# A change to a kernel

A Trainium2 kernel in raw Bass. Each change is traced through the code before it is run; then its result is given, and at the end why.

## The inputs

From the reference program:

~~~python
D_MODEL = 1024
BATCH = 1
SEQ = 256
DEPTH = 2
GRID_W = 64
CTX_LEN = 256
EPS = 1e-6
ROPE_BASE = 10000.0
QBLK = 128
HEAD_DIM = 64
SWA_HEADS = 4
SWA_KV_HEADS = 2
WINDOW = 128
DIFF_HEADS = 4
DIFF_QK_DIM = 32
DIFF_V_DIM = 64
MLA_HEADS = 4
MLA_Q_RANK = 192
MLA_KV_RANK = 128
MLA_NOPE = 64
MLA_ROPE = 32
MLA_V = 64
GDN_HEADS = 4
GDN_DK = 64
GDN_DV = 64
GDN_CONV = 5
GDN_CHUNK = 64
GDN_QKV = 2 * GDN_HEADS * GDN_DK + GDN_HEADS * GDN_DV
N_EXPERTS = 64
N_GROUPS = 8
TOPK_GROUPS = 4
TOP_K = 6
EXPERT_FF = 256
SHARED_FF = 256
ROUTED_SCALE = 2.5
MOE_BLOCK = 128
IN_SPLITS = (
    SWA_HEADS * HEAD_DIM,
    SWA_KV_HEADS * HEAD_DIM,
    SWA_KV_HEADS * HEAD_DIM,
    DIFF_HEADS * 2 * DIFF_QK_DIM,
    DIFF_HEADS * 2 * DIFF_QK_DIM,
    DIFF_HEADS * DIFF_V_DIM,
    MLA_Q_RANK,
    MLA_KV_RANK,
    MLA_ROPE,
    GDN_QKV,
    GDN_HEADS * GDN_DV,
    GDN_HEADS,
    GDN_HEADS,
    GDN_HEADS,
    GDN_HEADS,
)
IN_WIDTH = sum(IN_SPLITS)
~~~

The reference program's inputs, by name, type and shape:

~~~text
x: float32 [1, 256, 1024]
c: float32 [1, 1024]
ctx: float32 [1, 256, 1024]
c_ctx: float32 [1024]
w_ada: float32 [2, 1024, 6144]
b_ada: float32 [2, 6144]
norm1_g: float32 [2, 1024]
norm2_g: float32 [2, 1024]
w_in: float32 [2, 1024, 2672]
w_out: float32 [2, 1024, 1024]
swa_sinks: float32 [2, 4]
diff_lq1: float32 [2, 32]
diff_lk1: float32 [2, 32]
diff_lq2: float32 [2, 32]
diff_lk2: float32 [2, 32]
diff_norm_g: float32 [2, 64]
mla_q_norm_g: float32 [2, 192]
mla_kv_norm_g: float32 [2, 128]
mla_w_uq: float32 [2, 192, 384]
mla_w_ukv: float32 [2, 128, 512]
gdn_conv_w: float32 [2, 5, 768]
gdn_a_log_f: float32 [2, 4]
gdn_a_log_b: float32 [2, 4]
gdn_dt_bias_f: float32 [2, 4]
gdn_dt_bias_b: float32 [2, 4]
gdn_norm_g: float32 [2, 64]
moe_w_router: float32 [2, 1024, 64]
moe_bias: float32 [2, 64]
moe_w_gate: float32 [2, 64, 1024, 256]
moe_w_up: float32 [2, 64, 1024, 256]
moe_w_down: float32 [2, 64, 256, 1024]
shared_w_gate: float32 [2, 1024, 256]
shared_w_up: float32 [2, 1024, 256]
shared_w_down: float32 [2, 256, 1024]
final_norm_g: float32 [1024]
~~~

## The kernel

This version passes the check below. Parts that the changes do not touch are left out, as marked.

~~~python
from contextlib import ExitStack
import math
import numpy as np
import concourse.bass as bass
from concourse import mybir
from concourse.alu_op_type import AluOpType as ALU
ACT = mybir.ActivationFunctionType
AX = mybir.AxisListType
F32 = mybir.dt.float32
I32 = mybir.dt.int32
P = 128
D, KD = 1024, 1024 // P
SEQ = 256
T, NT, NLAT = 512, 4, 2
# ... lines 15 to 41 left out
    assert [count[k] for k in 'WPL'] == [FULL[1], MIDDLE // 2, LIGHT // 4]
# ... lines 43 to 126 left out
class Steps:
# ... lines 128 to 137 left out
    def done(self, engine, step, layer, *at, by=1):
        name = self.name(engine, step, layer)
        self.count[name] = self.count.get(name, 0) + by
        key = (engine, step, layer, *at)
        assert key not in self.seen, key
        self.seen[key] = self.count[name]
        return self.sem(name), by
    def after(self, engine, step, layer, *at):
        name = self.name(engine, step, layer)
        value = self.known[(engine, step, layer, *at)] if self.known else 1
        return self.sem(name), value
LATE = [(0, j, h) for j in range(3, 8) for h in range(2)] + [(1, j, h) for j in range(8) for h in range(2)]
# ... lines 150 to 165 left out
def build(nc, io, out, known):
    with ExitStack() as ctx:
        st = Steps(nc, ctx, known)
        done, after = st.done, st.after
# ... lines 170 to 179 left out
        h_t = sb('h_t', KD * T)
# ... lines 181 to 189 left out
        ARENA = 21296
        arena = sb('arena', ARENA)
        bank = [ctx.enter_context(nc.psum_tensor(f'bank{b}', [P, 512], F32)) for b in range(8)]
        def C(name):
            return cst[:, CO[name][0]:CO[name][1]]
        def area(at, *dims, parts=P, dt=None):
            n = int(np.prod(dims))
            assert at + n <= ARENA, (at, n)
            v = arena[0:parts, at:at + n]
            if dt is not None:
                v = v.bitcast(dt)
            if len(dims) == 2:
                v = v.rearrange("p (a b) -> p a b", b=dims[1])
            if len(dims) == 3:
                v = v.rearrange("p (a b c) -> p a b c", b=dims[1], c=dims[2])
            return v, at + n
        ident, ones = C('ident'), C('ones')
# ... lines 207 to 214 left out
        DZ, at = area(0, NT, 272)
        GP, at_gdn = area(at, 6, 520)
        x_rows, _ = area(at_gdn, NT, D)
        AV, at = area(at_gdn, NT, 128)
        BV, at = area(at, NT, 256)
# ... lines 220 to 229 left out
        QAT, at = area(at_qa, 2, T)
        KAT, at = area(at, T)
        RW, _ = area(at + T, 2, 768)
        DQT, at = area(at, 2, T)
# ... lines 234 to 236 left out
        DKT, at = area(at, 2, T)
        CV, _ = area(at, 6, T)
        PX = [PX3[:, q] for q in range(3)] + [area(at + 512, 512)[0]] + [ring[:, 2 * SLOT + 2048 + 512 * q:2 * SLOT + 2560 + 512 * q] for q in range(4)]
        CQT, at = area(at, 2, T, parts=96)
        CKT, at = area(at, T)
        KV, at = area(at, NT, 512)
        at_kf = at
        KF, at = area(at_kf, NT * 4, 96)
# ... lines 245 to 250 left out
        SM, at = area(at, 512)
        NEGM, at = area(at, NT, 16)
        SUMS, at = area(at, NT, 16)
        RINV, at = area(at, NT, 16)
        ESINK, at = area(at, NT, 4)
        SST, at = area(at, NT, 4)
        GT, _ = area(NT * 272, NT, 768)
        at = at_gdn + 6 * T
        GQ, at = area(at, NT, 512, parts=64)
        GK, at = area(at, NT, 512, parts=64)
        at_w = at + 8 * NT * 8
        GA, at = area(ARENA - 256, NT, 8)
        GG, at = area(at, NT, 8)
        GB, at = area(at, NT, 8)
        GC, at = area(at, NT, 8)
        GN, at = area(at, NT, 8)
        GW, _ = area(at, NT * 8)
        GD, at = area(at, NT, 8)
        EG, at = area(at, NT, 8)
        EKD, at = area(at, NT, 8)
# ... lines 271 to 285 left out
        WK, at = area(0, NT, 6)
        WS, at = area(at, NT)
        VT, at = (arena[0:NE, at:at + T], at + T)
        LST, at = (arena[0:NE, at:at + T], at + T)
        LEFT, at = area(at, 1)
        COLS = NE * (T // CAP + 1)
        KEYS, at = area(at, NE, parts=NE)
        PERM, at = area(at, NE, parts=NE)
        RANKC, at = area(at, 8, parts=NE)
        MASK, at = area(at, NT, NE)
        EID, at = area(at, NE, parts=1, dt=I32)
        TOKF = arena[:, at + 160:at + 160 + N_SETS + 2 * NE]
        CODI, at = (arena[:, at:at + COLS].bitcast(I32), at + COLS)
        TOKI, at = (arena[:, at:at + COLS].bitcast(I32), at + COLS)
        cix, at = (arena[:, at:at + 3].bitcast(I32), at + 3)
        tix, at = (arena[:, at:at + 3].bitcast(I32), at + 3)
        at_sh = at
        HR, _ = area(at_sh, NT, D)
        xg, at = area(at, 3, D)
        SH1, _ = area(at + 2 * T, 2, T)
        SH2, _ = area(at + 4 * T, 2, T)
        xgT, at = area(at, 2, D)
        sg, at = area(at, 2, FF)
        hh, at = area(at, 2, FF)
        hhT, at = area(at, 2, FF)
        extra_at, fifth_at = ARENA - SLOT, ARENA - 2 * SLOT
        assert at <= fifth_at, (at, fifth_at)
        rstd2_s, at = area(fifth_at, T)
        rstd2_t, at = area(at, T)
        LG, at = area(at, NT, 64)
        CH, at = area(at, NT, 64)
        TOP8, at = area(at, NT * 8, 8)
        GSC, at = area(at, NT, 8)
        GT8, at = area(at, NT, 8)
        GIX, at = area(at, NT, 8, dt=I32)
        GIF, at = area(at, NT, 8)
        GMK, at = area(at, NT, 8)
        OHG, at = area(at, NT * 4, 8)
        E8, at = area(at, NT, 8)
        EIX, at = area(at, NT, 8, dt=I32)
        EIF, at = area(at, NT, 8)
        OH, at = area(at, NT * 6, 64)
        OH2, at = area(at, NT * 6, 64)
        VC, at = area(at, NT, 64)
        SCORES, at = area(at, T)
        SHIFT, at = area(at, 2)
        assert at <= extra_at, (at, extra_at)
        NSQ = arena[:, ARENA - KD * T:ARENA].rearrange("p (c t) -> p c t", t=T)
        SQ = arena[:, ARENA - 4 * D:ARENA].rearrange("p (i n) -> p i n", n=D)
# ... lines 335 to 341 stand in the diff
        TOK_MORE = bc[0][:, SEQ:SEQ + 1]
# ... lines 343 to 349 stand in the diff
            return ring[:, q * SLOT:(q + 1) * SLOT]
        def chunk(l, kind, j=0):
            return slot(SLOT_OF[l, kind, j])
# ... lines 353 to 365 left out
        def expert_views(v):
            gu = v[:, 0:2 * KD * FF].rearrange("p (g k n) -> p g k n", g=2, n=FF)
            return gu, v[:, 2 * KD * FF:].rearrange("p (c n) -> p c n", n=D)
# ... lines 369 to 375 left out
        def latent(l):
            return l == DEPTH - 1
        def tiles(l):
            return NLAT if latent(l) else NT
# ... lines 380 to 388 left out
        def keys_alone(l, i):
            return latent(l) and i >= NLAT
# ... lines 391 to 437 left out
        def _(sp):
            def load_chunk(l, kind, j):
                before = BEFORE[l, kind, j]
                if kind == 'router':
                    sp.wait_ge(*after('DVE', 'gdn.end', l))
                elif before:
                    sp.wait_ge(*freed(*before))
                elif l > 0 and (kind, j) != ('in', 3):
                    sp.wait_ge(*after('PE', 'comb.turn', l - 1, SLOT_OF[l, kind, j] + 1))
                elif l > 0:
                    sp.wait_ge(*after('DMA', f'comb{NT - 1}.rows', 0, l - 1))
                    sp.wait_ge(m_sem(l - 1, 'down_done'), len(moe_units(l - 1)))
                v, s = chunk(l, kind, j), st.sem(f'slot{SLOT_OF[l, kind, j]}_loaded')
                def put(dst, src):
                    sp.dma_start(dst, src).then_inc(s, 16)
# ... lines 453 to 486 left out
            def load_expert(l, e, n, gu_sem, dn_sem):
# ... lines 488 to 490 left out
                sp.dma_start(gu[:, 0], w[0].rearrange("(p k) n -> p k n", k=KD)).then_inc(gu_sem, 16)
                sp.dma_start(gu[:, 1], w[1].rearrange("(p k) n -> p k n", k=KD)).then_inc(gu_sem, 16)
                sp.dma_start(dn, w[2].rearrange("(p k) n -> p k n", k=2)).then_inc(dn_sem, 16)
            def load_unit(l, u):
# ... lines 495 to 497 left out
                for m, r in enumerate(unit):
# ... lines 499 to 501 left out
                    else:
                        e = sp.value_load(EID[0:1, r:r + 1], min_val=0, max_val=NE - 1)
                        at_e.append([w[bass.ds(e, 1)].rearrange("o a b -> (o a) b") for w in rows])
                    gu, _ = expert_views(expert_slot(l, n))
                    if n >= SLOTS:
                        sp.wait_ge(m_sem(l, 'up_done'), unit_of(l, n - SLOTS) + 1)
                    elif n == 4:
                        sp.wait_ge(*after('DVE', 'rt.wts', l))
                    elif n > 0:
                        sp.wait_ge(*freed(l, *EXPERT_AFTER[n]))
                    else:
                        sp.wait_ge(*after('DVE', 'gdn.end', l))
                    for g in range(2):
                        sp.dma_start(gu[:, g], at_e[m][g].rearrange("(p k) n -> p k n", k=KD)).then_inc(st.sem(f'gu{n % SLOTS}_loaded'), 16)
                for m, r in enumerate(unit):
                    n = n0 + m
                    _, dn = expert_views(expert_slot(l, n))
                    if n >= SLOTS:
                        sp.wait_ge(m_sem(l, 'down_done'), downs(l, unit_of(l, n - SLOTS) + 1))
                    sp.dma_start(dn, at_e[m][2].rearrange("(p k) n -> p k n", k=2)).then_inc(st.sem(f'dn{n % SLOTS}_loaded'), 16)
            def load_modulation():
                for k in range(len(LATE) - 4, len(LATE)):
                    sp.wait_ge(*after('DMA', f'comb{k % 4}.modulation', 0, k))
                for lw in range(DEPTH):
                    n = 48 - MOD_FROM[lw]
                    src = mod_rows[P * lw:P * lw + P].rearrange("(s r) (m n) -> r m s n", r=32, n=P)
                    for g in range(2):
                        sp.dma_start(MODR[lw][g * n:g * n + n], src[g, MOD_FROM[lw]:48]).then_inc(*done('DMA', 'x.modulation', 0, lw, g, by=16))
            sp.dma_start(cst[:], io['cst'][:, 0:NC]).then_inc(*done('DMA', 'cst.all', 0, by=16))
            for s, name in enumerate(('x', 'ctx')):
                sp.dma_start(x_rows[:, 2 * s:2 * s + 2, :], io[name][0].rearrange("(i p) n -> p i n", p=P)
                             ).then_inc(*done('DMA', 'x.rows', 0, s, by=16))
            load_rows(sp, 0)
            for j in range(3):
                load_chunk(0, 'ada', j)
            for l in range(DEPTH):
                if l > 0:
                    sp.wait_ge(*after('DMA', f'comb{NT - 1}.rows', 0, l - 1))
                    sp.dma_start(TOKENS, io['cst'][:, NC:NC + SEQ]).then_inc(*done('DMA', 'cst.tokens', 0, by=16))
                for lw, kind, j, _ in ring_chunks()[l][3 if l == 0 else 0:]:
                    if (lw, kind) == (0, 'router'):
# ... lines 543 to 549 stand in the diff
                    load_chunk(lw, kind, j)
                sp.wait_ge(*after('DVE', 'rt.ids', l))
                for u in range(len(moe_units(l))):
                    load_unit(l, u)
                n_units, rounds = len(moe_units(l)), len(more_starts(l))
                sp.wait_ge(*after('DVE', 'rt.flag', l))
                with sp.If(sp.value_load(flags[0:1, l:l + 1], min_val=0, max_val=NE * CODES) > 0):
                    with sp.Fori(0, NE) as e:
                        sp.wait_ge(m_sem(l, 'down_done'), downs(l, rounds) * e + downs(l, n_units))
                        load_expert(l, e, 0, m_sem(l, 'more_loaded'), m_sem(l, 'more_loaded'))
                    sp.wait_ge(m_sem(l, 'down_done'), downs(l, NE * rounds + n_units))
        SCAN = {
            'rb': [('Pool', 'scan.cum')], 'kk': [], 'qk': [],
# ... lines 563 to 568 left out
            'm': [('DVE', 'scan.z3'), ('Pool', 'scan.n')], 'mt': [('DVE', 'scan.z3')],
            'x0': [('Pool', 'scan.rk')],
# ... lines 571 to 573 left out
            'qgt': [('Pool', 'scan.qg')],
            'ws0': [('ACT', 'scan.wt')], 'sn0': [('DVE', 'scan.v0'), ('Pool', 'scan.kdec')],
# ... lines 576 to 583 left out
        def skip_scan(l, s, d, name):
            unread = scan_tile(s, d) >= tiles(l)
# ... lines 586 to 687 left out
        def _(pe):
            def mm(o, a, b, first=True, last=True):
                return pe.matmul(o, a, b, start=first, stop=last)
            def tr(o, a):
                return pe.transpose(o, a, ident[0:a.shape[0], 0:a.shape[0]])
            def wait(*step):
                pe.wait_ge(*after(*step))
            def stay_busy(b, n):
                for _ in range(n):
                    mm(bank[b][:], ident, cst[:, 0:512])
            def squares_sum(l, norm, n, sq):
                for c in range(KD):
                    wait('ACT', norm + '.sq', l, c)
                    last = mm(bank[6][:, 0:n], ones, sq[:, c, 0:n], c == 0, c == KD - 1)
                last.then_inc(*done('PE', norm + '.sum', l))
# ... lines 703 to 710 left out
            def turn_modulation(j):
# ... lines 712 to 715 left out
                last.then_inc(*done('PE', 'mod.turn', 0, j))
            def modulate_half(k):
                lw, j, h = LATE[k]
                pe.wait_ge(*loaded(lw, 'half', 2 * j + h))
                if k >= 1:
                    wait('ACT', 'mod.rows', *LATE[k - 1])
                w = kview(chunk(lw, 'half', 2 * j + h), 384)
                for q in range(KD):
# ... lines 724 to 729 stand in the diff
                for strip in range(4):
                    last = mm(o[:, MOD_COLS[lw]:MOD_COLS[lw] + n], MODR[lw][:, strip, :], ident[0:n, 0:n], strip == 0, strip == 3)
                last.then_inc(*done('PE', 'mod.late', lw))
# ... lines 733 to 742 left out
            for l in range(DEPTH):
                n_tok = P * tiles(l)
# ... lines 745 to 748 left out
                if l == 0:
                    for j in range(3):
# ... lines 751 to 753 left out
                        if j == 1:
                            squares_sum(0, 'norm1', T, hT)
# ... lines 756 to 762 stand in the diff
                        wait('ACT', 'conv.silu', l, 3 if half == 0 else 5)
                    else:
# ... lines 765 to 768 left out
                for u in range(UNITS):
                    if u >= 4:
                        wait(evac_engine(u), 'proj.out', l, u - 4)
                    if u < 6:
                        if u == 0:
# ... lines 774 to 782 stand in the diff
                        pi, i = divmod(u - 6, NT)
                        j, a, _, _ = PIECES[pi]
                        if i == 0:
# ... lines 786 to 796 left out
                for k, (src, _, r, _) in enumerate(TR):
                    if k == 0:
                        wait('DVE', 'rope.a.sum', l)
# ... lines 800 to 803 left out
                    if k == 3:
                        wait('DVE', 'rope.b.sum', l)
# ... lines 806 to 809 left out
                    if k == 7:
                        stay_busy(3, 4 if l == 0 else 6)
# ... lines 812 to 835 left out
                for k, (src, _, r, _) in enumerate(TM):
                    if k == 0:
                        wait('ACT', 'up.out', l, 0)
                        stay_busy(6, 2)
                        wait('DVE', 'rope.q.sum', l)
                        wait('ACT', 'up.out', l, 2)
                        wait('DVE', 'up.out', l, 3)
                    if k == 4:
                        wait('Pool', 'kf.rope', l)
# ... lines 845 to 883 left out
                wait('DVE', 'att.y', l, tiles(l) - 1, 1)
# ... lines 885 to 892 left out
                wait('Pool', 'kf.norm', l)
# ... lines 894 to 996 left out
                last.then_inc(*done('PE', 'rt.logits', l, tiles(l) - 1))
# ... lines 998 to 1147 left out
                def start_sum():
                    for i in range(NLAT):
                        for half in range(2):
                            wait('ACT', 'xg.stream', l, i, half)
# ... lines 1152 to 1221 left out
                with pe.If(pe.value_load(flags[0:1, l:l + 1], min_val=0, max_val=NE * CODES) > 0):
                    pe.wait_ge(m_sem(l, 'more_dropped'), (n_tok - CAP) // 8 + latent(l))
                    if latent(l):
                        pe.wait_ge(m_sem(l, 'yy_dve'), 2 * n_units)
                    for k, q in enumerate(starts):
                        last = tr(bank[3 if latent(l) else 6][:, NE * k:NE * k + NE], LST[:, q:q + CAP])
                    last.then_inc(m_sem(l, 'more_turned'), 1)
                    with pe.Fori(0, NE) as e:
                        for k in range(more):
# ... lines 1231 to 1233 left out
                            if latent(l):
# ... lines 1235 to 1252 left out
                            else:
# ... lines 1254 to 1258 left out
                                    last = mm(bank[2][:].rearrange("p (g n) -> p g n", g=2), xgT[:, 0, P * c:P * c + P], gu[:, :, c, :],
                                              c == 0, c == KD - 1)
# ... lines 1261 to 1271 stand in the diff
                    stay_busy(0, 20)
                    wait('Pool', 'xg.diag', l)
                    for i in range(tiles(l)):
                        wait('DVE', 'comb.sum', l, i, 3)
                        if i >= 2:
                            wait('DVE', 'comb.x', l, i - 2, KD - 1)
                        for c in range(KD):
                            o, d = bank[comb_bank(i, c)][:, P * (c % 4):P * (c % 4) + P], slice(P * c, P * c + P)
                            mm(o, YC[:, i % 2, d], ident, True, False)
# ... lines 1281 to 1291 stand in the diff
                dve.wait_ge(*after(*step))
            def copy_out(k, dst, src, factor=1.0):
                if factor == 1.0:
                    return dve.tensor_copy(dst, src)
                return dve.tensor_scalar(dst, src, factor, None, ALU.mult)
            def tt(o, a, b, op=ALU.mult):
                return dve.tensor_tensor(o, a, b, op)
            def stt(o, a, s, b, op0=ALU.mult, op1=ALU.mult):
                return dve.scalar_tensor_tensor(out=o, in0=a, scalar=s, in1=b, op0=op0, op1=op1)
            def bcast(v, *shape):
                return v.unsqueeze(len(v.shape)).broadcast_to(tuple(shape))
            def rope(l, name, v, heads, dim, cos, sin, a, b):
                half = dim // 2
                shape = (P, 2, heads, dim)
                c = cos.rearrange("p (i n) -> p i n", n=dim).unsqueeze(2).broadcast_to(shape)
                s = sin.rearrange("p (i n) -> p i n", n=dim).unsqueeze(2).broadcast_to(shape)
# ... lines 1308 to 1313 left out
                tt(v, a, b, ALU.add).then_inc(*done('DVE', name + '.sum', l))
            def inverse_root(l, norm, n):
                wait('ACT', norm + '.root', l)
                dve.reciprocal(v_rt[:, 0:n], v_rs[:, 0:n]).then_inc(*done('DVE', norm + '.rstd', l))
                wait('DVE', norm + '.rstd', l)
            def add_bias(lw, part, m0, m1):
                md = mod_views(lw)[0]
                if part == 0:
                    src = bank[7][:, 2 * m0:2 * m1].rearrange("p (m g) -> p m g", g=2)
                else:
                    wait('PE', 'mod.late', DEPTH - 1)
                    src = bank[scan_bank(0, 3, 1, 'sn0')][:, MOD_COLS[lw]:MOD_COLS[lw] + 2 * (m1 - m0)].rearrange("p (g m) -> p m g", g=2)
                tt(md[:, m0:m1], src, bcast(cols[lw][:, m0:m1], P, m1 - m0, 2), ALU.add).then_inc(*done('DVE', 'mod.bias', lw, part))
                wait('DVE', 'mod.bias', lw, part)
            def gain(lw, n):
                md, am = mod_views(lw)
                stt(am[:, n], md[:, 8 + 24 * n:16 + 24 * n], 1.0, bcast(cols[lw][:, 48 + 8 * n:56 + 8 * n], P, KD, 2), ALU.add, ALU.mult
                    ).then_inc(*done('DVE', 'mod.gain', lw, n))
            wait('PE', 'start.cols', 0)
            dve.tensor_copy(cols[0][:], bank[0][:, 0:118]).then_inc(*done('DVE', 'start.cols', 0, 0))
            for c in range(1, KD, 2):
                wait('PE', 'start.x', 0, c)
                dve.tensor_copy(xT[:, c], bank[(c + 1) % 8][:]).then_inc(*done('DVE', 'start.x', 0, c))
            for l in range(DEPTH):
                n_tok = P * tiles(l)
                streams = range(2) if not latent(l) else range(1)
# ... lines 1340 to 1342 left out
                if l == 0:
                    for j in range(3):
                        wait('PE', 'mod.chunk', 0, j)
                        if j >= 2:
                            wait('PE', 'mod.turn', 0, j - 2)
# ... lines 1348 to 1351 left out
                if l == 0:
                    inverse_root(l, 'norm1', T)
                if l == 0:
                    wait('PE', 'mod.turn', 0, 2)
# ... lines 1356 to 1358 left out
                def scaled(lw, c, g):
                    q = slice(SEQ * g, SEQ * g + SEQ)
                    stt(hT[:, c, q], xT[:, c, q], mod_views(lw)[1][:, 0, c, g:g + 1], rstd_t[:, q]).then_inc(*done('DVE', 'norm1.scale', lw, c, g))
                def scaled_half(lw, g):
                    q = slice(SEQ * g, SEQ * g + SEQ)
                    wait('ACT', 'norm1.root', lw, g)
                    dve.reciprocal(rstd_t[:, q], rstd_s[:, q]).then_inc(*done('DVE', 'norm1.rstd', lw, g))
                    wait('DVE', 'norm1.rstd', lw, g)
                    for c in range(KD):
                        scaled(lw, c, g)
                if l == 0:
                    for c in range(KD):
                        for g in range(2):
# ... lines 1372 to 1378 stand in the diff
                    src = GP[:, c].rearrange("p (g n) -> p g n", g=2)[:, :, tap:tap + 256]
                    dst = CV[:, c].rearrange("p (g n) -> p g n", g=2)
                    wgt = cols[l][:, 88 + 6 * tap + c:89 + 6 * tap + c]
# ... lines 1382 to 1388 left out
                for u in range(1, UNITS, 2):
# ... lines 1390 to 1408 left out
                    if u == 17:
                        wait('ACT', 'proj.out', l, 14)
                        wait('DVE', 'proj.out', l, 15)
                        wait('DVE', 'rope.a.sum', l)
# ... lines 1413 to 1417 left out
                        dve.tensor_copy(GT[:, n // 2, 512:768], bank[7][:, 0:256]).then_inc(*done('DVE', 'gt.out', l, n))
                wait('ACT', 'lat.root', l)
                dve.reciprocal(SST[:, :, 2:4], SST[:, :, 2:4]).then_inc(*done('DVE', 'lat.rstd', l))
                wait('DVE', 'rope.b.sum', l)
# ... lines 1422 to 1446 left out
                for k in range(1, len(TM), 2):
                    _, dst, r, f = TM[k]
                    wait('PE', 'tm.unit', l, k)
                    if k == 1:
                        wait('Pool', 'kf.rope', l)
# ... lines 1452 to 1456 left out
                dve.tensor_reduce(lamt[:, 0:2], b[:, 516:580].rearrange("p (a n) -> p a n", n=32), AX.X, ALU.add
                                  ).then_inc(*done('DVE', 'lam.sum', l))
# ... lines 1459 to 1470 left out
                            dve.tensor_reduce(NEGM[:, i, m:m + 1], src, AX.X, ALU.max, negate=True).then_inc(*done('DVE', 'att.max', l, u))
# ... lines 1472 to 1479 left out
                                dve.tensor_reduce(RINV[:, i, m:m + 1], src, AX.X, ALU.max).then_inc(*done('DVE', 'att.rowmax', l, u))
# ... lines 1481 to 1489 left out
                            dve.tensor_copy(PXT[:, t % 4, 0:n], bank[4 + t % 2][:, 0:n]).then_inc(*done('DVE', 'att.pt', l, t))
# ... lines 1491 to 1504 left out
                        tt(GA, ga, per_tile(b[:, 652:660]), ALU.add).then_inc(*done('DVE', 'gate.a', l))
                        wait('DVE', 'gate.a', l)
                        dve.tensor_scalar(GN, GA, -1.0, None, ALU.mult).then_inc(*done('DVE', 'gate.n', l))
# ... lines 1508 to 1511 left out
                        dve.tensor_scalar(GB, GB, 1.0, None, ALU.add).then_inc(*done('DVE', 'gate.b1', l))
# ... lines 1513 to 1518 left out
                        stt(GG, GA, -1.0, per_tile(NEXP)).then_inc(*done('DVE', 'gate.g', l))
                        wait('DVE', 'gate.beta', l)
                        dve.tensor_scalar(GN, GB, -1.0, None, ALU.mult).then_inc(*done('DVE', 'gate.nb', l))
                        wait('ACT', 'lam.exp', l)
                        stt(lamt[:, 4:5], lamt[:, 3:4], -lam_init, lamt[:, 2:3], ALU.add, ALU.subtract).then_inc(*done('DVE', 'lam.neg', l))
                        dve.tensor_scalar(b[:, 320:384], b[:, 320:384], 1.0 - lam_init, None, ALU.mult).then_inc(*done('DVE', 'lam.gain', l))
# ... lines 1525 to 1527 left out
                        dve.tensor_reduce(GW[:, a], QSQ[:, a, :], AX.X, ALU.add).then_inc(*done('DVE', 'qk.ss', l, step - 8))
# ... lines 1529 to 1533 left out
                        dve.tensor_scalar(gw3[:, :, 0:4], gw3[:, :, 0:4], 64 ** -0.5, None, ALU.mult).then_inc(*done('DVE', 'qk.qscale', l))
# ... lines 1535 to 1560 left out
                    dve.tensor_reduce(GNS[:, 0:4 * nt], DSQ[:, 0:4 * nt, :], AX.X, ALU.add).then_inc(*done('DVE', 'dif.ss', l))
# ... lines 1562 to 1571 left out
                dve.tensor_copy(GC, bank[0][:, 0:32].rearrange("p (i n) -> p i n", n=8)).then_inc(*done('DVE', 'gc.out', l))
# ... lines 1573 to 1580 left out
                    dve.tensor_copy(GK[:, n // 2, :], bank[turn_bank(n)][0:64, :]).then_inc(*done('DVE', 'gq.out', l, n))
# ... lines 1582 to 1687 left out
                dve.tensor_reduce(GNS[:, 0:4 * nt], GSQ[:, 0:4 * nt, :], AX.X, ALU.add).then_inc(*done('DVE', 'gout.ss', l))
# ... lines 1689 to 1700 left out
                    dve.tensor_copy(YT[:, c, 0:n_tok], bank[c % 4][:, 0:n_tok]).then_inc(*done('DVE', 'yt.out', l, c))
# ... lines 1702 to 1712 left out
                dve.tensor_copy(SHIFT, bank[5][:, 0:2]).then_inc(*done('DVE', 'rt.scaled', l))
# ... lines 1714 to 1751 left out
                dve.tensor_copy(GIF[:, 0:nt], GIX[:, 0:nt]).then_inc(*done('DVE', 'rt.gfloat', l))
# ... lines 1753 to 1958 left out
                def weigh(i):
                    wait('DMA', f'comb{i}.rows', 0, l)
                    wait('ACT', 'rt.first', l, i)
                    for k in range(1, 4):
                        if k > 1:
                            wait('DVE', 'comb.sum', l, i, k - 1)
                        yc = YC[:, i % 2, :]
                        stt(yc, YR[i][:, k, :], WK[:, i, k:k + 1], yc, ALU.mult, ALU.add).then_inc(*done('DVE', 'comb.sum', l, i, k))
                def add_rows(i):
                    wait('PE', 'comb.turn', l, i)
                    q, g = slice(P * i, P * i + P), i // NLAT
                    for c in range(KD):
                        stt(xT[:, c, q], bank[comb_bank(i, c)][:, P * (c % 4):P * (c % 4) + P], md[:, 40 + c, g:g + 1], xT[:, c, q],
                            ALU.mult, ALU.add).then_inc(*done('DVE', 'comb.x', l, i, c))
                if latent(l):
                    for i in range(NLAT):
                        wait('ACT', 'fin.sq', 0, i, HALVES[1])
                        tt(FSS[:, 4 + i:5 + i], FSS[:, 2 * i:2 * i + 1], FSS[:, 2 * i + 1:2 * i + 2], ALU.add).then_inc(*done('DVE', 'fin.ss', 0, i))
                        wait('ACT', 'fin.root', 0, i)
# ... lines 1978 to 1981 left out
                                bank[4 + 2 * i + half][:].rearrange("p (c t) -> p c t", t=SEQ), FRT[:, 2 + i:3 + i],
                                GAIN[:, 2 * half:2 * half + 2]).then_inc(*done('DVE', 'fin.rows', 0, i, half))
                else:
# ... lines 1985 to 1994 stand in the diff
                act.wait_ge(*after(*step))
            def copy_out(dst, src, factor=1.0):
# ... lines 1997 to 1999 left out
            eps, one = C('eps'), C('ones')[:, 0:1]
            def squares(l, norm, n):
                for c in range(KD):
                    func(hT[:, c, 0:n], xT[:, c, 0:n], ACT.Square).then_inc(*done('ACT', norm + '.sq', l, c))
            def root(l, norm, n, dst):
                wait('PE', norm + '.sum', l)
                func(dst[:, 0:n], bank[6][:, 0:n], ACT.Sqrt, bias=eps, scale=1.0 / D).then_inc(*done('ACT', norm + '.root', l))
            def tile_squares(l, i):
                wait('DVE', 'comb.x', l, i, KD - 1)
                func(SQ[:, i, :].rearrange("p (c t) -> p c t", t=P), xT[:, :, P * i:P * i + P], ACT.Square).then_inc(*done('ACT', 'norm1.sq', l + 1, i))
            def half_root(l, g):
                wait('PE', 'norm1.sum', l, 2 * g + 1)
                q = slice(SEQ * g, SEQ * g + SEQ)
                func(rstd_s[:, q], bank[2][:, q], ACT.Sqrt, bias=eps, scale=1.0 / D).then_inc(*done('ACT', 'norm1.root', l, g))
            wait('DVE', 'start.cols', 0, 0)
            wait('Pool', 'start.cond', 0)
# ... lines 2016 to 2019 left out
            for l in range(DEPTH):
                n_tok, nt = P * tiles(l), tiles(l)
                streams = range(2) if not latent(l) else range(1)
                md = mod[l][:].rearrange("p (m g) -> p m g", g=2)
                b = bc[l]
                if l == 0:
                    wait('DVE', 'start.x', 0, 7)
# ... lines 2027 to 2041 stand in the diff
                    if u % 2 == 0:
                        if u >= 6:
                            pi, i = divmod(u - 6, NT)
# ... lines 2045 to 2057 left out
                    if l == 0:
                        wait('PE', 'mod.half', *LATE[u])
                        if u >= 4:
                            wait('DMA', f'comb{u % 4}.modulation', 0, u - 4)
                        copy_out(RWH[:, u % 4, :], bank[4][:, 0:384]).then_inc(*done('ACT', 'mod.rows', *LATE[u]))
                        lw, j, h = LATE[u]
                        wait('ACT', 'mod.rows', *LATE[u])
                        act.dma_start(mod_rows[P * lw:P * lw + P, 768 * j + 384 * h:768 * j + 384 * h + 384], RWH[:, u % 4, :]
                                      ).then_inc(*done('DMA', f'comb{u % 4}.modulation', 0, u, by=16))
# ... lines 2067 to 2072 left out
                for i in range(NT):
                    for q, (a_, n_) in enumerate(((0, 192), (192, 128))):
                        if i or q:
                            wait('ACT', 'lat.sq', l, i if q else i - 1, 1 - q)
                        func(SM[:, 0:n_], CC[:, i, a_:a_ + n_], ACT.Square, accum_out=SST[:, i, q:q + 1]).then_inc(*done('ACT', 'lat.sq', l, i, q))
                wait('ACT', 'lat.sq', l, NT - 1, 1)
                func(SST[:, :, 2], SST[:, :, 0], ACT.Sqrt, bias=eps, scale=1.0 / 192)
                func(SST[:, :, 3], SST[:, :, 1], ACT.Sqrt, bias=eps, scale=1.0 / 128).then_inc(*done('ACT', 'lat.root', l))
                for k in range(0, len(TR), 2):
                    _, dst, r, f = TR[k]
                    wait('PE', 'tr.unit', l, k)
                    if k == 0:
                        wait('DVE', 'rope.k.sum', l)
# ... lines 2086 to 2091 left out
                for k in range(0, len(TM), 2):
                    _, dst, r, f = TM[k]
                    wait('PE', 'tm.unit', l, k)
                    if k == 0:
                        wait('Pool', 'kf.rope', l)
                    copy_out(dst[0:r], bank[(6 + k) % 8][0:r, :], f).then_inc(*done('ACT', 'tm.out', l, k))
                pairs = 8 * nt
                wait('Pool', 'kf.rope', l)
                for step in range(pairs + 2):
# ... lines 2101 to 2121 left out
                    if step == 2:
                        wait('DVE', 'lam.sum', l)
# ... lines 2124 to 2129 left out
                        func(GG, GG, ACT.Ln, bias=one).then_inc(*done('ACT', 'gate.ln', l))
                    if step in (0, 1, 3, 8):
                        n = (0, 1, 3, 8).index(step)
                        wait('DVE', 'gt.out', l, 7)
                        func(QSQ[:, 8 * n:8 * n + 8, :].rearrange("p h n -> p (h n)"), GT[:, n, 0:512], ACT.Square).then_inc(*done('ACT', 'qk.sq', l, n))
                    if step == 10:
                        wait('DVE', 'qk.ss', l, 1)
                        func(GW, GW, ACT.Sqrt, bias=eps).then_inc(*done('ACT', 'qk.root', l))
# ... lines 2138 to 2193 left out
                def shift(c):
# ... lines 2195 to 2198 left out
                    last.then_inc(*done('ACT', 'norm2.bias', l, c))
# ... lines 2200 to 2239 left out
                if latent(l):
                    wait('DVE', 'rt.wts', l)
                    for i in range(NLAT):
                        for half in range(2):
                            wait('PE', 'xg.stream', l, i, half)
                            copy_out(yy[:, i, 512 * half:512 * half + 512], bank[4 + 2 * i + half][:]).then_inc(*done('ACT', 'xg.stream', l, i, half))
                    by_code = wk_rows.rearrange("(i p e) o -> p i (e o)", p=P, e=8)
                    act.dma_start(by_code[:, :, 0:TOPK], WK[:, 0:tiles(l), :]).then_inc(*done('DMA', 'x.weights', 0, 0, by=16))
                    act.dma_start(by_code[:, :, TOPK:8], WK[:, 0:tiles(l), 0:8 - TOPK]).then_inc(*done('DMA', 'x.weights', 0, 1, by=16))
# ... lines 2249 to 2254 left out
                else:
                    wait('DVE', 'mod.bias', 1, 1)
# ... lines 2257 to 2260 left out
                with act.If(act.value_load(flags[0:1, l:l + 1], min_val=0, max_val=NE * CODES) > 0):
                    if latent(l):
# ... lines 2263 to 2274 left out
                def weigh_first(i):
                    wait('DMA', f'comb{i}.rows', 0, l)
                    if i >= 2:
                        wait('PE', 'comb.turn', l, i - 2)
                    copy_out(YC[:, i % 2, :], YR[i][:, 0, :], WK[:, i, 0:1]).then_inc(*done('ACT', 'rt.first', l, i))
                y_k = y_rows.rearrange("(t e) n -> t e n", e=8)
                if latent(l):
                    func(FRT[:, 0:1], eps, ACT.Sqrt).then_inc(*done('ACT', 'fin.table', 0))
                    for i in range(NLAT):
                        for k, half in enumerate(HALVES):
                            act.wait_ge(m_sem(l, 'acc_part'), 2 * i + k + 1)
                            if k:
                                wait('ACT', 'fin.sq', 0, i, HALVES[0])
                            elif i:
                                wait('ACT', 'fin.sq', 0, i - 1, HALVES[1])
                            func(sg.rearrange("p r n -> p (r n)"), bank[4 + 2 * i + half][:], ACT.Square, accum_out=FSS[:, 2 * i + half:2 * i + half + 1]
                                 ).then_inc(*done('ACT', 'fin.sq', 0, i, half))
                        wait('ACT', 'fin.table', 0)
                        wait('DVE', 'fin.ss', 0, i)
                        func(FRT[:, i:i + 1], FSS[:, 4 + i:5 + i], ACT.Sqrt, bias=eps, scale=1.0 / D).then_inc(*done('ACT', 'fin.root', 0, i))
                else:
                    for i in range(nt):
# ... lines 2297 to 2299 left out
                        act.dma_start(YR[i], y_k[P * i:P * i + P, 0:TOPK, :]).then_inc(*done('DMA', f'comb{i}.rows', 0, l, by=16))
                    weigh_first(0)
                    weigh_first(1)
                    weigh_first(2)
# ... lines 2304 to 2312 stand in the diff
                    act.dma_start(out[0, P * i:P * i + P, 512 * half:512 * half + 512], HR[:, i, 512 * half:512 * half + 512]
                                  ).then_inc(*done('DMA', 'result.out', 0, i, half, by=16))
            wait('DMA', 'result.out', 0, NLAT - 1, HALVES[1])
        @block.gpsimd
        def _(pool):
            def wait(*step):
                pool.wait_ge(*after(*step))
            def tt(o, a, b, op=ALU.mult):
                return pool.tensor_tensor(o, a, b, op)
            def load_vectors(l):
# ... lines 2323 to 2331 left out
                assert q == BCW
            pool.memset(cond[:], 0.0).then_inc(*done('Pool', 'start.cond', 0))
            pool.memset(GP, 0.0).then_inc(*done('Pool', 'pad.zero', 0))
            wait('PE', 'proj.unit', 0, 3, 1)
            load_vectors(0)
            for l in range(DEPTH):
                n_tok = P * tiles(l)
                if l > 0:
                    wait('DVE', 'comb.x', l - 1, NT - 1, KD - 1)
                    pool.memset(GP, 0.0).then_inc(*done('Pool', 'pad.zero', l))
                for v in range(4, 8):
                    wait(evac_engine(v), 'up.out', l, v)
                wait('DVE', 'rope.k.sum', l)
                if l == 0:
                    for k in range(len(LATE) - 4, len(LATE)):
                        wait('DMA', f'comb{k % 4}.modulation', 0, k)
                kf = KF.rearrange("p (i h) n -> p i h n", h=4)
                pool.tensor_copy(KF[:, :, 0:64], KV.rearrange("p i (h n) -> p (i h) n", n=128)[:, :, 0:64]).then_inc(*done('Pool', 'kf.own', l))
                pool.tensor_copy(kf[:, :, :, 64:96], CC[:, :, 320:352].unsqueeze(2).broadcast_to((P, NT, 4, 32))
                                 ).then_inc(*done('Pool', 'kf.rope', l))
# ... lines 2352 to 2356 left out
                tt(qk, qk, GW.rearrange("p (i h) -> p i h", h=8).unsqueeze(3).broadcast_to((P, NT, 8, 64))).then_inc(*done('Pool', 'kf.norm', l))
                wait('Pool', 'kf.norm', l)
                wait('DVE', 'gate.nb', l)
                heads = lambda v: v.rearrange("p (h n) -> p h n", h=4)
                for s, name in POOL_SCAN:
                    for d in range(2):
# ... lines 2363 to 2376 left out
                        elif name == 'rv':
                            if s > 0:
                                wait('PE', 'scan.x0', l, s - 1, d)
                            elif d == 0:
                                wait('ACT', 'gc.ekd', l)
                                tt(BEG, GB, EG).then_inc(*done('Pool', 'scan.beg', l))
                            last = tt(r[:, :, 0:64], v, four(GB[:, i, 4 * d:4 * d + 4]))
                        elif name == 'rk':
                            wait('Pool', 'scan.beg', l)
# ... lines 2386 to 2400 left out
                if l > 0:
                    wait('PE', 'out.unit', l, KD - 1)
                    pool.memset(xg[:, 2], 0.0).then_inc(*done('Pool', 'xg.zero', l))
                wait('DVE', 'norm2.rstd', l)
                wait('PE', 'rt.products', l)
                for c in range(KD):
                    if SCALED_BY[c] == 'Pool':
                        tt(hT[:, c, 0:n_tok], hT[:, c, 0:n_tok], rstd2_t[:, 0:n_tok]).then_inc(*done('Pool', 'norm2.scale', l, c))
# ... lines 2409 to 2411 left out
                last.then_inc(*done('Pool', 'xg.wprod', l))
                wait('DMA', 'h2row0.out', l, tiles(l) - 2)
                wait('DMA', 'h2row1.out', l, tiles(l) - 1)
                if l > 0:
                    wait('Pool', 'xg.zero', l)
# ... lines 2417 to 2437 left out
                def gather_rows(u):
                    q = unit_column(l, u)
                    pool.indirect_dma_start(xg[:, u % RING, :], None, h2_rows, bass.IndirectOffsetOnAxis(ap=TOKI[:, q:q + 1], axis=0),
# ... lines 2441 to 2445 left out
                def gather_set(n):
                    q = SETS[n][0]
                    pool.indirect_dma_start(xg[:, n % RING, :], None, h2_rows, bass.IndirectOffsetOnAxis(ap=TOKI[:, q:q + 1], axis=0),
# ... lines 2449 to 2454 left out
                if latent(l):
                    for n in range(RING):
                        gather_set(n)
                    pool.memset(WSL, 0.0).then_inc(*done('Pool', 'xg.weights', l))
                    wait('DMA', 'x.weights', 0, 1)
                    wait('Pool', 'xg.weights', l)
# ... lines 2461 to 2471 left out
                else:
                    for u in range(RING):
                        gather_rows(u)
                    for u in range(n_units):
# ... lines 2476 to 2479 left out
                            gather_rows(u + RING)
                        pool.wait_ge(m_sem(l, 'yy_dve'), u + 1)
                        pool.wait_ge(m_sem(l, 'yy_act'), u + 1)
# ... lines 2483 to 2491 stand in the diff
                    pool.wait_ge(m_sem(l, 'more_codes'), 2 + latent(l))
                    with pool.Fori(0, NE * more) as q:
                        if latent(l):
# ... lines 2495 to 2500 left out
                            pool.indirect_dma_start(WSL[:, N_SETS:N_SETS + 1], None, wk_rows, bass.IndirectOffsetOnAxis(ap=cix[:, 0:1], axis=0),
                                                    bounds_check=last_weight, oob_is_err=False).then_inc(m_sem(l, 'w_loaded0'), 16)
# ... lines 2503 to 2508 stand in the diff
         'gdn_a_log_f', 'gdn_a_log_b', 'gdn_dt_bias_f', 'gdn_dt_bias_b', 'gdn_norm_g', 'moe_w_router', 'moe_bias', 'moe_w_gate',
         'moe_w_up', 'moe_w_down', 'shared_w_gate', 'shared_w_up', 'shared_w_down', 'final_norm_g')
def program(nc, arrays, known):
    io = {n: nc.dram_tensor('in_' + n, a.shape, F32, kind="ExternalInput").ap() for n, a in arrays.items()}
    out = nc.dram_tensor('out_0', (1, SEQ, D), F32, kind="ExternalOutput").ap()
# ... lines 2514 to 2524 left out
~~~

## The check

Each version is built for the chip and then run in the instruction-level simulator with its race detector on. The run must end, and the outputs must be finite and agree with the reference within bounds. A version can fail by a data race, a semaphore race, a deadlock, NaN or inf, wrong values, a read of memory that it has not written, or a refusal by the build. The simulator fills memory that was never written with NaN and refuses most reads of bytes that still belong to an earlier tile.

## Change 1, to the kernel above

~~~diff
--- before.py
+++ after.py
@@ -335,7 +335,8 @@
         yy = h_t[:, 0:3 * D].rearrange("p (a b) -> p a b", b=D)
         rows_at, at = area(at_sh, 12, D)
         YR = [rows_at[:, 0:TOPK], rows_at[:, TOPK:2 * TOPK]] + [ring[:, q * SLOT:(q + 1) * SLOT].rearrange("p (k n) -> p k n", n=D) for q in (1, 2)]
-        YC = h_t[:, 0:2 * D].rearrange("p (a n) -> p a n", n=D)
+        YC, at = area(at, 2, D)
+        assert at <= ARENA - 4 * D, (at, ARENA - 4 * D)
         SEL = h_t[:, 3 * D:3 * D + 2 * SEQ].rearrange("p (q t) -> p q t", t=SEQ)
         WSL = h_t[:, 3 * D + 2 * SEQ:3 * D + 2 * SEQ + N_SETS + 1]
         TOKENS = bc[0][:, 0:SEQ]
@@ -343,7 +344,7 @@
         GATE = xT[:, 0:4, SEQ:T]
         GAIN = xT[:, 4:8, SEQ:T]
         FSS, FRT = GNS[:, 0:8], GNS[:, 8:12]
-        DG = h_t[:, 3 * D:4 * D].rearrange("p (i k t) -> p i k t", k=2, t=P)
+        DG = SQ[:, NT - 1].rearrange("p (i k t) -> p i k t", k=2, t=P)
         def slot(q):
             if q >= 4:
                 return ring[:, 2 * SLOT + (q - 4) * SLOT // 2:2 * SLOT + (q - 3) * SLOT // 2]
@@ -543,7 +544,7 @@
                         load_modulation()
                     if (lw, kind, j) == (1, 'out', 0):
                         sp.wait_ge(*after('DMA', 'x.gate', 0))
-                        sp.wait_ge(*after('ACT', 'norm1.bias', 1, KD - 1))
+                        sp.wait_ge(*after('ACT', 'norm1.bias', 1, KD - 1, 1))
                         for n, (dst, src) in enumerate(((GATE, gate_row[0]), (GAIN, io['final_norm_g']))):
                             sp.dma_start(dst, src.partition_broadcast(P).rearrange("p (c t) -> p c t", t=SEQ)
                                          ).then_inc(*done('DMA', 'cst.final', 0, n, by=16))
@@ -724,6 +725,11 @@
                     rows4 = slice(32 * (q % 4), 32 * (q % 4) + 32)
                     last = mm(bank[4][rows4, 0:384], SC[:, q, :], w[:, q, :], q < 4, q >= 4)
                 last.then_inc(*done('PE', 'mod.half', lw, j, h))
+            def tile_squares_sum(lw, i):
+                wait('ACT', 'norm1.sq', lw, i)
+                for c in range(KD):
+                    last = mm(bank[2][:, P * i:P * i + P], ones, SQ[:, i, P * c:P * c + P], c == 0, c == KD - 1)
+                last.then_inc(*done('PE', 'norm1.sum', lw, i))
             def turn_late(lw):
                 wait('DMA', 'x.modulation', 0, DEPTH - 1, 1)
                 n, o = 2 * (48 - MOD_FROM[lw]), bank[scan_bank(0, 3, 1, 'sn0')]
@@ -756,7 +762,8 @@
                         if j >= 1:
                             turn_modulation(j - 1)
                     turn_modulation(2)
-                stay_busy(5 if l == 0 else 0, 3 if l == 0 else 4)
+                if l == 0:
+                    stay_busy(5, 3)
                 def turn_gdn(n):
                     i, half = divmod(n, 2)
                     if i == 0:
@@ -774,9 +781,12 @@
                             pe.wait_ge(*loaded(l, 'in', 3))
                             w = kview(chunk(l, 'in', 3), 768)
                         n = scan_tokens(l, u)
+                        if l > 0 and u == 1:
+                            tile_squares_sum(l, NT - 1)
+                            wait('DVE', 'comb.x', l - 1, NT - 1, KD - 1)
                         for k in range(KD):
-                            if u == 0:
-                                wait('ACT', 'norm1.bias', l, k)
+                            if u == 0 or l > 0 and u == 2:
+                                wait('ACT', 'norm1.bias', l, k, 0 if l > 0 and u == 0 else 1)
                             last = mm(bank[u % 4][:, 0:n], w[:, k, P * u:P * u + P], hT[:, k, 0:n], k == 0, k == KD - 1)
                         last.then_inc(*done('PE', 'proj.dqkv', l, u))
                     else:
@@ -1261,11 +1271,6 @@
                                 last.then_inc(m_sem(l, 'up_done'), 1)
                                 inner_turn(q, 0)
                                 down(q, 0, (0,), 0)
-                def tile_squares_sum(i):
-                    wait('ACT', 'norm1.sq', l + 1, i)
-                    for c in range(KD):
-                        last = mm(bank[2][:, P * i:P * i + P], ones, SQ[:, i, P * c:P * c + P], c == 0, c == KD - 1)
-                    last.then_inc(*done('PE', 'norm1.sum', l + 1, i))
                 if latent(l):
                     accumulate(N_SETS - 1)
                 else:
@@ -1281,11 +1286,11 @@
                             for k in (4, 5):
                                 last = mm(o, YR[i][:, k, d], DG[:, i, k - 4, :], False, k == 5)
                         last.then_inc(*done('PE', 'comb.turn', l, i))
-                        if i >= 2:
-                            tile_squares_sum(i - 2)
-                    for i in range(tiles(l) - 2, tiles(l)):
-                        tile_squares_sum(i)
-                    wait('DVE', 'comb.x', l, tiles(l) - 1, KD - 1)
+                        if i == 2:
+                            tile_squares_sum(l + 1, 0)
+                            tile_squares_sum(l + 1, 1)
+                    wait('ACT', 'norm1.root', l + 1, 0)
+                    tile_squares_sum(l + 1, 2)
         @block.vector
         def _(dve):
             def wait(*step):
@@ -1372,7 +1377,7 @@
                             scaled(0, c, g)
                 else:
                     scaled_half(l, 1)
-                wait('ACT', 'norm1.bias', l, KD - 1)
+                wait('ACT', 'norm1.bias', l, KD - 1, 1)
                 wait('Pool', 'pad.zero', l)
                 def convolve(n):
                     tap, c = divmod(n, 6)
@@ -1985,10 +1990,10 @@
                     for i in range(nt + 1):
                         if i < nt:
                             weigh(i)
+                        if i == nt:
+                            scaled_half(l + 1, 0)
                         if i >= 1:
                             add_rows(i - 1)
-                    wait('PE', 'comb.turn', l, nt - 1)
-                    scaled_half(l + 1, 0)
         @block.scalar
         def _(act):
             def wait(*step):
@@ -2027,15 +2032,16 @@
                     wait('ACT', 'start.x', 0, 6)
                     squares(l, 'norm1', T)
                     root(l, 'norm1', T, rstd_s)
-                else:
-                    half_root(l, 1)
                 for n in range(2 * KD):
+                    if l > 0 and n == KD:
+                        tile_squares(l - 1, NT - 1)
+                        half_root(l, 1)
                     c, g = divmod(n, 2) if l == 0 else (n % KD, n // KD)
                     wait('DVE', 'norm1.scale', l, c, g)
                     q = slice(SEQ * g, SEQ * g + SEQ)
                     last = func(hT[:, c, q], hT[:, c, q], ACT.Identity, bias=md[:, c, g:g + 1])
-                    if g == 1:
-                        last.then_inc(*done('ACT', 'norm1.bias', l, c))
+                    if g == 1 or l > 0:
+                        last.then_inc(*done('ACT', 'norm1.bias', l, c, g))
                 wait('Pool', 'pad.zero', l)
                 wait('DVE', 'norm1.scale', l, KD - 1, 1)
                 for u in range(UNITS):
@@ -2304,9 +2310,8 @@
                     tile_squares(l, 0)
                     weigh_first(3)
                     tile_squares(l, 1)
+                    tile_squares(l, 2)
                     half_root(l + 1, 0)
-                    tile_squares(l, 2)
-                    tile_squares(l, 3)
             for i in range(NLAT):
                 for half in HALVES:
                     wait('DVE', 'fin.rows', 0, i, half)
@@ -2483,9 +2488,6 @@
                         if u >= RING:
                             pool.wait_ge(m_sem(l, f'yy_sent{u % RING}'), 16 * (u // RING))
                         scatter_rows(u)
-                    wait('DVE', 'rt.wts', l)
-                    tt(DG[:, 0:tiles(l)], ident.unsqueeze(1).unsqueeze(1).broadcast_to((P, tiles(l), 2, P)),
-                       WK[:, 0:tiles(l), 4:6].unsqueeze(3).broadcast_to((P, tiles(l), 2, P))).then_inc(*done('Pool', 'xg.diag', l))
                 more = len(more_starts(l))
                 wait('DVE', 'rt.flag', l)
                 with pool.If(pool.value_load(flags[0:1, l:l + 1], min_val=0, max_val=NE * CODES) > 0):
@@ -2503,6 +2505,10 @@
                         else:
                             gather(NE + q, 0, n_units + q)
                             scatter(NE + q, n_units + q, 0, 16 * q + 16 * in_slot(l, 0))
+                if not latent(l):
+                    wait('DVE', 'rt.wts', l)
+                    tt(DG[:, 0:tiles(l)], ident.unsqueeze(1).unsqueeze(1).broadcast_to((P, tiles(l), 2, P)),
+                       WK[:, 0:tiles(l), 4:6].unsqueeze(3).broadcast_to((P, tiles(l), 2, P))).then_inc(*done('Pool', 'xg.diag', l))
         return st.seen
 NAMES = ('x', 'c', 'ctx', 'c_ctx', 'w_ada', 'b_ada', 'norm1_g', 'norm2_g', 'w_in', 'w_out', 'swa_sinks', 'diff_lq1', 'diff_lk1',
          'diff_lq2', 'diff_lk2', 'diff_norm_g', 'mla_q_norm_g', 'mla_kv_norm_g', 'mla_w_uq', 'mla_w_ukv', 'gdn_conv_w',
~~~

### Trace

1. The hunks in order.
- `YC` moves from `h_t[:, 0:2*D]` to the arena after `rows_at`, with an assert.
- `DG` moves from `h_t` to `SQ[:, NT - 1]`, the last 1024 arena columns.
- The SP wait before `GATE`/`GAIN` uses key `(1, KD-1, 1)`.
- `tile_squares_sum(lw, i)` becomes a PE helper (bank 2).
- `stay_busy` on bank 0 goes for l = 1.
- PE `dqkv` units 0 and 2 get a split wait on `norm1.bias`. Tile 3's sum goes before unit 1.
- At the tail of the combine, PE sums tiles 0 and 1 after turn 2, and tile 2 after `norm1.root` 0. The final `comb.x` wait goes.
- The DVE convolution wait gets its new key.
- DVE runs `scaled_half(l + 1, 0)` before `add_rows(3)`, and its `comb.turn` wait goes.
- ACT moves tile 3's squares and `half_root(l, 1)` to n = KD and increments for g = 0 too. `tile_squares(l, 2)` precedes `half_root(l + 1, 0)`.
- The Pool write of `DG` moves behind the overflow block.

2. Space. Up to `at_sh`: WK 24, WS 4, VT 512, LST 512, LEFT 1, KEYS 64, PERM 64, RANKC 8, MASK 256, EID 64 = 1509 columns. `CODI` and `TOKI` add 2·COLS, and `cix`, `tix` add 6. CAP is not printed. The older assert `at <= fifth_at` = 21296 - 12288 = 9008, with 6656 columns after `at_sh`, bounds `at_sh` by 2352. So `YC` ends at no more than 2352 + 14336 = 16688, below 17200. In bytes that is 66752 against 68800. The assert holds, and the arena does not grow.

3. Who owns `YC`'s new columns? With CAP = 128, `at_sh` = 2155 and `YC` is 14443..16491, across the fifth and extra expert slots. Its first writer is `weigh_first(0)`, behind `comb0.rows`, which loads expert results. The printed Pool loop waits `yy_dve` and `yy_act` up to u + 1 before each scatter, and those evacuations follow PE's last reads of the weights. The load's own wait is in lines 2297 to 2299, left out, but reading `y_rows` needs every scatter, and the `rows_at` load already landed on the fifth slot. `SQ` starts at 17200, so there is no overlap with `YC`. Reuse of a `YC` half is held by `wait('PE', 'comb.turn', l, i - 2)`.

4. `DG` occupies 20272..21296, inside the extra slot. Shape: 4·2·128 = 1024 = D, which matches. Could Pool overwrite down weights still in use? The write stands after `yy_dve`/`yy_act` reached n_units, so every PE down product is complete. Overflow experts load with index 0, the extra slot, and the write stands behind Pool's overflow block. Both operands are SBUF, legal for Pool. Could ACT overwrite `DG` while PE still reads it? `SQ[:, 3]` is written only by `tile_squares(l - 1, NT - 1)`, whose wait is `comb.x` (l-1, 3, 7). That follows `comb.turn` 3, after the last `DG` read. Closed. Tiles 0 to 2 of `SQ` end at 20272 exactly.

5. Does the later `xg.diag` make a cycle? PE finishes its own `If` block before `wait('Pool', 'xg.diag', l)`. Pool finishes its own, which needs only overflow work from PE, and then increments. No cycle.

6. The combine, l = 0. ACT: first 0, 1, 2, squares 0, first 3, squares 1, squares 2, root 0. DVE: weigh 0; weigh 1, add 0; weigh 2, add 1; weigh 3, add 2; scale half 0, add 3. PE: turn 0, 1, 2, sums 0 and 1, turn 3, wait root 0, sum 2.
- PE at i = 2 needs squares 1, which needs first 3 (turn 1) and `comb.x` 1 (turn 1). Both precede.
- ACT squares 2 need `comb.x` 2, hence turn 2, whose increment is issued before the sums. Fine.
- Root 0 needs sum 1, issued before turn 3. DVE scaling needs root 0, and add 3 needs turn 3. Turn 3 needs `comb.sum` 3 and `comb.x` 1, both before the scaling. No cycle.

7. Layer 1 start. ACT takes n = 0..7 with `norm1.scale` (c, 0), available before `add_rows(3)`. At n = 8 it waits `comb.x` 3, squares tile 3, and then waits `norm1.sum` (1, 3). PE does unit 0 after `norm1.bias` (1, k, 0), then `tile_squares_sum(l, 3)`, giving that sum. DVE finishes add 3 and enters `scaled_half(1, 1)`, which waits root 1. PE unit 2 waits `norm1.bias` (1, k, 1). The chain squares 3, sum 3, root 1, scale, bias, unit 2 is acyclic.

8. PSUM bank 2. The Trainium skill's PSUM page makes an ACT read beside a PE write in one bank and quadrant a collision, even at disjoint columns. Root 0 reads columns 0:256; the next PE write is sum 2, behind `wait('ACT', 'norm1.root', l + 1, 0)`. Root 1 reads 256:512 after sum 3. The next bank 2 write is unit 2 (`bank[u % 4]`), behind bias half 1, which follows root 1 through DVE. Closed. The sums are complete groups one after another, so a cleared bit harms none.

9. Bank 0. Unit 0 now writes it without `comb.x` 3, since `norm1.bias` half 0 no longer implies it. If tile 3 were turned in bank 0, DVE could be reading it. `comb_bank` is left out. Four banks serve two tiles in flight, and bank 2 is excluded by the sums; the printed lines show no use of bank 0 by tile 3. Unit 1 follows an explicit `comb.x` 3 wait, so bank 1 is covered. This stays the open point.

10. Does unit 0 read only half 0? It reads `hT[:, k, 0:n]` with `n = scan_tokens(l, u)`, left out. Units 0 and 1 are the 256 query columns of `GDN_QKV`, keys and values start at unit 2, and layer 1 uses only two query tiles. The wait switches to half 1 exactly at u = 2, so n = 256 fits. With n = 512, unit 0 would read half 1 before it is scaled; nothing printed shows that.

11. Early scaling writes `hT` columns 0:256 of each c. `YC` and `DG` have left `h_t`; `yy` there is sent before any rows return, and DVE has waited `comb3.rows`. `xT` tokens 0:256 were finished by adds 0 and 1, while add 3 touches tokens 384:512. ACT squares go to `SQ`. Closed.

12. Keys. At l = 1, ACT creates (c, 0) for n < 8 and (c, 1) afterwards, each once. At l = 0 only g = 1 is created, and PE's expression chooses 1 there. SP, PE and DVE use five-part keys. `norm1.sq` and `norm1.sum` run 0, 1, 2, 3 in issue order on their engines. For `GATE`/`GAIN`, bias (7, 1) follows both the scaling and tile 3's squares, so `xT` from token 256 is free.

13. Next-layer arena writes. `pad.zero` waits `comb.x` 3, so the rows under `GP` are no longer read. Ring reloads keep `comb.turn` at slot + 1: turn 2 for `YR[2]` in slot 1, turn 3 for `YR[3]` in slot 2.

14. Weighing. No printed line yields a fault. The riskiest new access is unit 0's early product: its data is closed by `norm1.bias` (1, k, 0), its bank and token count rest on helpers not printed. The `DG`/`SQ[3]` alias closes with the `comb.x` wait in `tile_squares`. The forecast is a pass, with a data race on bank 0 as the residual risk.

Verdict before the run: it passes the check (chance of passing: 81 in 100).

### Result

The version passed the check.

## Why change 1 passed

A near version failed with a data race:

~~~text
PsumBankConflict: PSUM bank conflict (core 0): PE WRITE(bank2) and the earlier Activation READ(bank2) both use PSUM bank 2, partitions 0-31, and nothing orders them: the earlier instruction is Activation instruction #611 and engine PE is only synchronized with Activation instructions through #610.
Prior Instruction I-18030 : ACT Activation wait:S[PE_norm1_1]>=2 out=[dt.float32@arena_set+5744:[[21296, 128], [1, 256]]] in=[dt.float32@bank2_set:[[512, 128], [1, 256]], dt.float32@cst_set+2584:[[2653, 128], [1, 1]], 0.0009765625, 0] func=ActivationFunctionType.Sqrt  update:S[ACT_norm1_1]++1
[cut]
~~~

From that version to this one:

~~~diff
--- before.py
+++ after.py
@@ -1290,4 +1290,5 @@
                             tile_squares_sum(l + 1, 0)
                             tile_squares_sum(l + 1, 1)
+                    wait('ACT', 'norm1.root', l + 1, 0)
                     tile_squares_sum(l + 1, 2)
         @block.vector
~~~

The place most easily broken is PSUM bank 2 at the end of layer 0's combine. `half_root(l + 1, 0)` makes ACT read `bank[2][:, q]`, columns 0 to 255, once `norm1.sum` has reached 2. PE then writes columns 256 to 383 of the same bank in `tile_squares_sum(l + 1, 2)`. That helper itself waits only for `wait('ACT', 'norm1.sq', lw, i)`. ACT issues `tile_squares(l, 2)` just before `half_root(l + 1, 0)`, so the squares wait covers ACT only up to the instruction before the Sqrt.

The near version lacks `wait('ACT', 'norm1.root', l + 1, 0)`. Its message says exactly this: the earlier ACT instruction is #611, a Sqrt over 256 columns waiting `S[PE_norm1_1]>=2`, and PE is synchronized only through #610. With the added wait, PE starts sum 2 only after that read completes.

The deciding rule is that a PE write and an ACT read in one bank and 32-partition quadrant must be ordered, even at disjoint columns. The PSUM page of the Trainium skill states it, and the message enforces it.

For the second root, ACT reads columns 256 to 511 after sum 3. The next printed PE write to bank 2 is unit 2, held by `norm1.bias` for half 1, which follows root 1 through `norm1.scale`.

The trace in hindsight. The forecast was right. Step 8 decided it: it names the bank 2 pair, the disjoint columns and the wait that orders them, which is what the near version's message confirms. Its claim that root 1 reads 256:512 agrees with `q = slice(SEQ * g, SEQ * g + SEQ)`.

Step 9 rested on the unprinted `comb_bank` and step 10 on the unprinted `scan_tokens`; the pass shows no simulator conflict from either. Step 3 left open the load's own wait in the omitted lines before `YR[i]`; the pass shows no simulator conflict there. It also took CAP as 128, which the pass does not show, though the bound in step 2 does not need it. Nothing here was run on a chip.

To carry over. When a PSUM reduction is split so that one engine reads finished columns while PE goes on to other columns of the same bank, check that PE waits for the read itself or for something that follows it; a wait on the reader's preceding instruction does not cover it.
